# A change to a kernel

A Trainium2 kernel in raw Bass. Each change is traced through the code before it is run; then its result is given, and at the end why.

## The inputs

From the reference program:

~~~python
D_MODEL = 1024
BATCH = 1
SEQ = 256
DEPTH = 2
DEC_BATCH = 8
DEC_SEQ = 4
PAST_LEN = 256
PAGE_SIZE = 128
N_A_LAYERS = DEPTH // 2
N_B_LAYERS = DEPTH - N_A_LAYERS
GDN_DK = 128
GDN_DV = 128
GDN_HEADS = D_MODEL // GDN_DK
GDN_QK = GDN_HEADS * GDN_DK
GDN_VW = GDN_HEADS * GDN_DV
GDN_CONV_CH = 2 * GDN_QK + GDN_VW
GDN_IN = GDN_CONV_CH + GDN_VW + 2 * GDN_HEADS
CONV_W = 4
GDN_CHUNK = 64
DIFF_HEADS = 8
DIFF_DH = D_MODEL // (2 * DIFF_HEADS)
ROPE_THETA = 10000.0
Q_BLOCK = 128
N_GROUPS = 4
EXP_PER_GROUP = 8
N_EXPERTS = N_GROUPS * EXP_PER_GROUP
D_FF_EXPERT = 512
TOP_K = 2
MOE_BLOCK = 128
EPS = 1e-6
kernel_name = 'yoco_gdn_diffattn_hmoe_step'
F32 = jnp.float32
~~~

The reference program's inputs, by name, type and shape:

~~~text
x_prompt: float32 [1, 256, 1024]
x_sample: float32 [8, 4, 1024]
state_delta: float32 [1, 8, 8, 128, 128]
state_conv: float32 [1, 8, 3, 3072]
cache_k: float32 [20, 128, 8, 128]
cache_v: float32 [20, 128, 8, 128]
page_table: int32 [8, 2]
norm_a: float32 [1, 1024]
w_in_a: float32 [1, 1024, 4112]
conv_w_a: float32 [1, 4, 3072]
a_log: float32 [1, 8]
dt_bias: float32 [1, 8]
onorm_a: float32 [1, 128]
w_out_a: float32 [1, 1024, 1024]
kv_norm: float32 [1024]
w_kv: float32 [1024, 2048]
norm_b: float32 [1, 1024]
w_q_b: float32 [1, 1024, 1024]
lam_b: float32 [1, 4, 64]
subln_b: float32 [1, 128]
w_out_b: float32 [1, 1024, 1024]
norm_m: float32 [2, 1024]
w_rg: float32 [2, 1024, 4]
b_rg: float32 [2, 4]
w_re: float32 [2, 1024, 32]
b_re: float32 [2, 32]
w_gate_e: float32 [2, 32, 1024, 512]
w_up_e: float32 [2, 32, 1024, 512]
w_down_e: float32 [2, 32, 512, 1024]
final_norm: float32 [1024]
~~~

## The kernel

This version passes the check below. Parts that the changes do not touch are left out, as marked.

~~~python
import math
from contextlib import ExitStack
import numpy as np
import concourse.bass as bass
from concourse import mybir
F32 = mybir.dt.float32
U32 = mybir.dt.uint32
I32 = mybir.dt.int32
ACT = mybir.ActivationFunctionType
ALU = mybir.AluOpType
AX = mybir.AxisListType
D_MODEL = 1024
SEQ = 256
DEC_BATCH = 8
# ... lines 15 to 20 left out
DK = 128
# ... lines 22 to 24 left out
DH = 64
# ... lines 26 to 32 left out
T_DEC = DEC_BATCH * DEC_SEQ
T_ALL = SEQ + T_DEC
# ... lines 35 to 96 left out
def gdn_phase(nc, m):
    ctx, sems = ExitStack(), []
    with ctx:
        def sb(name, shape, dt=F32):
            return ctx.enter_context(nc.sbuf_tensor(f"gdn_{name}", shape, dt))
# ... lines 102 to 104 left out
        NT, rows, H = TOK_TILES, TILE_ROWS, HEADS
        at = [slice(128 * t, 128 * t + rows[t]) for t in range(NT)]
        resid, ident, ones = m["resid"], m["ident"], m["ones"]
# ... lines 108 to 137 left out
        w_out = m["ring"][2][:].rearrange("p a n -> p (a n)").rearrange("p (h n) -> p h n", h=H)
# ... lines 139 to 180 left out
        oT = sb("oT", [128, 2, T_ALL])
# ... lines 182 to 199 left out
        B = [ctx.enter_context(nc.psum_tensor(f"gdn_bank{i}", [128, 512], F32)) for i in range(8)]
# ... lines 201 to 217 left out
        PAIRS = H // 2
# ... lines 219 to 246 left out
        def _(sp):
# ... lines 248 to 286 left out
            sp.dma_start(resid[0:128, 0, :], m["x_prompt"][0, at[0], :]).then_inc(s["x_in0"], 16)
            sp.dma_start(resid[0:128, 1, :], m["x_prompt"][0, at[1], :]).then_inc(s["x_in1"], 16)
            sp.dma_start(resid[0:T_DEC, 2, :], m["x_sample"].rearrange("b l d -> (b l) d")).then_inc(s["x_in2"], 16)
# ... lines 290 to 312 left out
            for p in range(PAIRS):
                if p == PAIRS - 1:
                    sp.wait_ge(s["proj"], 8 * PAIRS)
                    sp.dma_start(w_out[:, H - 2:], w_out_rows[:, H - 2:]).then_inc(s["wout_z_in"], 16)
# ... lines 317 to 325 left out
                if p == PAIRS - 2:
                    sp.wait_ge(s["proj"], 8 * PAIRS - 2)
                    sp.dma_start(w_out[:, 0:H - 2], w_out_rows[:, 0:H - 2]).then_inc(s["wout_in"], 16)
# ... lines 329 to 354 left out
            sp.wait_ge(s["out_made"], 5)
# ... lines 356 to 358 left out
        def _(pool):
# ... lines 360 to 374 left out
            def decay(p, a):
# ... lines 376 to 380 left out
                P.tensor_tensor(Sn[:, a], Sd[:, a], eLast[:, 2:, 2 * p + a:2 * p + a + 1].broadcast_to([128, DEC_BATCH, DK]), ALU.mult).then_inc(s["Sn_decayed"], 1)
            def spread(p, a):
# ... lines 383 to 385 left out
                P.tensor_tensor(uB[:, a], u[:, a, 2, :].unsqueeze(1).broadcast_to([128, 2, DK]),
                                row_seq.unsqueeze(2).broadcast_to([128, 2, DK]), ALU.mult).then_inc(s["uB_made"], 1)
            tails(0)
            for p in range(PAIRS):
                more = p + 1 < PAIRS
# ... lines 391 to 397 left out
        def _(act):
# ... lines 399 to 404 left out
            for t in range(NT):
# ... lines 406 to 409 left out
                A.activation(sq[0:r, :], resid[0:r, t, :], ACT.Square, accum_out=ss[0:r, t:t + 1]).then_inc(s["squares"], 1)
            act.wait_ge(s["squares"], NT + 1)
            A.activation(ss[:, :], ss[:, :], ACT.Sqrt, scale=1.0 / D_MODEL, bias=small[:, 0:1]).then_inc(s["roots"], 1)
# ... lines 413 to 442 left out
            def logs(p):
                for a in range(2):
                    act.wait_ge(s["sums2"], 2 * p + a + 1)
                    A.activation(rn[:, a, :], sum_bank(p, a)[:, 0:T_ALL], ACT.Ln, bias=small[:, 0:1]).then_inc(s["logs2"], 1)
            def head_logs(p):
                if p == 0:
                    act.wait_ge(s["tiny_set"], 1)
                for a in range(2):
# ... lines 451 to 453 left out
                    A.activation(osum[:, a, :], YB[a][:, 0:T_ALL], ACT.Ln, scale=1.0 / DK, bias=small[:, 1:2]).then_inc(s["olog"], 1)
            def roots(p):
                act.wait_ge(s["logs2"], 2 * p + 2)
                for a in range(2):
                    A.activation(rn[:, a], rn[:, a], ACT.Exp, scale=-0.5).then_inc(s["roots2"], 1)
            def head_roots(p):
                act.wait_ge(s["olog"], 2 * p + 2)
                A.activation(osum[:], osum[:], ACT.Exp, scale=-0.5).then_inc(s["oroot"], 1)
            def decays(p):
                for a in range(2):
                    act.wait_ge(s["D_in"], 2 * p + a + 1)
                    A.activation(D[:, a, 0:256], D[:, a, 0:256], ACT.Exp).then_inc(s["D_made"], 1)
                    A.activation(D[0:T_DEC, a, 256:], D[0:T_DEC, a, 256:], ACT.Exp).then_inc(s["D_made"], 1)
                for a in range(2):
# ... lines 468 to 471 left out
                    A.activation(eGB[:, a, :], rows_b[:, 0, a, :], ACT.Exp).then_inc(s["eGB_made"], 1)
            def turned(p):
                for a in range(2):
# ... lines 475 to 478 left out
                    for t in range(2):
                        kt, vt = YB[a][:, 256 * t:256 * t + 128], YB[a][:, 256 * t + 128:256 * t + 256]
                        A.activation(vb[:, a, t, :], vt, ACT.Copy, scale=beta[:, t, h:h + 1]).then_inc(s["kv_kept"], 1)
                        A.activation(kg[:, a, t, :], kt, ACT.Copy, scale=beG[:, t, h:h + 1]).then_inc(s["kv_kept"], 1)
                        A.activation(kd[:, a, t, :], kt, ACT.Copy, scale=eL[:, t, h:h + 1]).then_inc(s["kv_kept"], 1)
                act.wait_ge(s["kv_T"], 3 * p + 3)
                for a in range(2):
                    h = 2 * p + a
                    kt, vt = CB[0][0:T_DEC, 256 * a:256 * a + 128], CB[0][0:T_DEC, 256 * a + 128:256 * a + 256]
                    for dst, src, by in ((vb, vt, beta), (kg, kt, beG)):
                        A.activation(dst[0:T_DEC, a, 2, :], src, ACT.Copy, scale=by[0:T_DEC, 2, h:h + 1]).then_inc(s["kv_kept"], 1)
                    if h == 0:
                        act.wait_ge(s["eLr_made"], 1)
                    A.activation(kd[:, a, 2, :], CB[0][:, 256 * a:256 * a + 128], ACT.Copy, scale=eLr[:, h:h + 1]).then_inc(s["kv_kept"], 1)
# ... lines 493 to 506 left out
            A.activation(gt[:], gt[:], ACT.Exp).then_inc(s["exp_out"], 1)
            A.activation(beta[:], beta[:], ACT.Exp).then_inc(s["exp_out"], 1)
            A.activation(ab_bias[:, 0, :], ab_bias[:, 0, :], ACT.Exp).then_inc(s["exp_out"], 1)
            evacuate(0, 2)
            act.wait_ge(s["soft_in"], 1)
            A.activation(gt[:], gt[:], ACT.Ln).then_inc(s["soft_out"], 1)
# ... lines 513 to 515 left out
            A.activation(eG[:], G[:], ACT.Exp).then_inc(s["decays_out"], 1)
            A.activation(eL[:], eL[:], ACT.Exp).then_inc(s["decays_out"], 1)
            A.activation(eLast[:], eLast[:], ACT.Exp).then_inc(s["decays_out"], 1)
# ... lines 519 to 531 left out
            for p in range(PAIRS):
                more = p + 1 < PAIRS
# ... lines 534 to 566 left out
        def _(dve):
# ... lines 568 to 575 left out
            V.memset(small[:, 1:2], EPS * EPS * DK).then_inc(s["tiny_set"], 1)
# ... lines 577 to 582 left out
            for t in range(NT):
                for j in range(2):
                    dve.wait_ge(s["xT_made"], 2 * t + (j + 1 if t < 2 else 2))
                    bank, w = (PB, NB, YB)[t], rows[t]
                    V.tensor_tensor(xT[:, 4 * j:4 * j + 4, at[t]], bank[j][:, 0:4 * w].rearrange("p (k r) -> p k r", k=4),
                                    gain[:, 4 * j:4 * j + 4].unsqueeze(2).broadcast_to([128, 4, w]), ALU.mult).then_inc(s["xT_kept"], 1)
            dve.wait_ge(s["roots"], 1)
            link(V.reciprocal(ss[:, :], ss[:, :]))
            for t in range(NT):
                r = rows[t]
                V.tensor_scalar(rdiag[0:r, at[t]], ident[0:r, 0:r], ss[0:r, t:t + 1], None, ALU.mult).then_inc(s["diag_made"], 1)
# ... lines 594 to 596 left out
            for j in range(2):
                v = xT[:, 4 * j:4 * j + 4, :]
                dve.wait_ge((s["raw_half"], s["proj"])[j], 1)
                V.tensor_tensor(v, v, rB[:].unsqueeze(1).broadcast_to([128, 4, T_ALL]), ALU.mult).then_inc(s["xT_scaled"], 1)
# ... lines 601 to 625 left out
            V.tensor_tensor(decg[:], g[0:T_DEC, 2, :].unsqueeze(1).broadcast_to([T_DEC, DEC_BATCH, H]),
                            dec_seq[0:T_DEC, :].unsqueeze(2).broadcast_to([T_DEC, DEC_BATCH, H]), ALU.mult).then_inc(s["gates_made"], 1)
# ... lines 628 to 671 left out
            def product(p, a):
# ... lines 673 to 676 left out
                V.tensor_tensor(KQD[:, a], NB[a][:, :].rearrange("p (t x i) -> p t x i", t=2, x=2),
                                D[:, a, 0:256].rearrange("p (t i) -> p t i", t=2).unsqueeze(2).broadcast_to([128, 2, 2, 128]), ALU.mult).then_inc(s["kqd_made"], 1)
# ... lines 679 to 697 left out
            def mask(p, n):
# ... lines 699 to 702 left out
                V.tensor_tensor(M[:, n % 2].rearrange("p a t i -> p (a t) i"), KQD[:, :, :, 0, :].rearrange("p a t i -> p (a t) i"),
                                levels[:, n, :].unsqueeze(1).broadcast_to([128, 4, 128]), ALU.mult).then_inc(s["masked"], 1)
# ... lines 705 to 715 left out
            def kept_last(p):
                dve.wait_ge(s["oroot"], p + 1)
                V.tensor_tensor(ozT[:, 2 * p:2 * p + 2, :], osum[:], oT[:], ALU.mult).then_inc(s["oz_made"], 1)
# ... lines 719 to 763 left out
            for p in range(PAIRS):
                more = p + 1 < PAIRS
# ... lines 766 to 782 left out
                for a in range(2):
                    V.scalar_tensor_tensor(osum[:, a, :], kbq[:, a, 1, :], EPS * DK * DK, kbq[:, a, 1, :], ALU.mult, ALU.mult).then_inc(s["cq_made"], 1)
# ... lines 785 to 817 left out
                for a in range(2):
# ... lines 819 to 821 left out
                    V.tensor_copy(oT[:, a, :], CB[a][:, 0:T_ALL]).then_inc(s["oT_kept"], 1)
# ... lines 823 to 845 left out
            for n, i in enumerate(OUT_ORDER):
                t, j = divmod(i, 2)
                dve.wait_ge(s["out_made"], n + 1)
                if t < 2:
                    half = resid[:, t, 512 * j:512 * j + 512]
                    V.tensor_tensor(half, half, (YB[0], YB[1], CB[0], PB[1])[i][:, :], ALU.add).then_inc(s["out_kept"], 1)
                else:
                    for c in range(4):
                        cols = resid[0:T_DEC, 2, 256 * c:256 * c + 256]
                        V.tensor_tensor(cols, cols, PB[0][32 * c:32 * c + 32, 0:256], ALU.add).then_inc(s["out_kept"], 1)
            dve.wait_ge(s["out_kept"], 8)
        @block.tensor
        def _(pe):
            T = nc.tensor
            def keep_busy(count):
                for _ in range(count):
                    T.matmul(CB[1][:, 0:128], idle[:, :], idle[:, :], start=True, stop=True)
# ... lines 863 to 865 left out
            for t in range(NT):
# ... lines 867 to 874 left out
                keep_busy((4, 3, 6)[t])
# ... lines 876 to 902 left out
            def conv_rows(p):
                pe.wait_ge(s["st_loaded"], 32 * p + 32)
                for a in range(2):
                    for j in range(3):
                        last = T.transpose(NB[1][:, 28 * (3 * a + j):28 * (3 * a + j) + 28], st_in[0:28, j, 128 * a:128 * a + 128], ident[0:28, 0:28])
# ... lines 908 to 930 left out
            def out_part(i, heads, bank, first, final):
                t, j = divmod(i, 2)
                for n, h in enumerate(heads):
                    if t < 2:
                        last = T.matmul(bank[:, :], ozT[:, h, at[t]], w_out[:, h, 512 * j:512 * j + 512], start=(first and n == 0), stop=(final and n == len(heads) - 1))
                    else:
                        for c in range(4):
                            last = T.matmul(bank[32 * c:32 * c + 32, 0:256], ozT[:, h, at[2]], w_out[:, h, 256 * c:256 * c + 256], start=(first and n == 0), stop=(final and n == len(heads) - 1),
                                            tile_position=(0, 32 * c))
                return last
# ... lines 941 to 948 left out
            def share(i, half):
                return out_part(i, range(3 * half, 3 * half + 3), PB[i % 2], half == 0, half == 1 and i < 3)
            def chain(p):
                q, more = p + 1, p + 1 < PAIRS
                for a in range(2):
# ... lines 954 to 956 left out
                    for t in range(2):
                        T.transpose(YB[a][:, 256 * t:256 * t + 128], kT[:, a, at[t]], ident[:, :])
                        last = T.transpose(YB[a][:, 256 * t + 128:256 * t + 256], qkv[:, a, 2, at[t]], ident[:, :])
# ... lines 960 to 973 left out
                for a in range(2):
                    for g in range(4):
                        T.matmul(CB[0][32 * g:32 * g + 32, 256 * a:256 * a + 128], kT[:, a, at[2]], ident[:, :], start=True, stop=True, tile_position=(0, 32 * g))
                    last = T.transpose(CB[0][0:T_DEC, 256 * a + 128:256 * a + 256], qkv[:, a, 2, at[2]], ident[:, :])
# ... lines 978 to 982 left out
                for n in range(1, LEVELS):
# ... lines 984 to 998 left out
                    if n == 1 and more:
                        conv_rows(q)
                    fill(p, n, (1,))
                    if not more:
                        i, half = divmod(n - 1, 2)
                        if n == 1:
                            pe.wait_ge(s["oz_made"], PAIRS - 2)
                            pe.wait_ge(s["wout_in"], 16)
# ... lines 1007 to 1028 left out
                if more:
# ... lines 1030 to 1050 left out
                if not more:
# ... lines 1052 to 1063 left out
                if not more:
# ... lines 1065 to 1076 left out
                if more:
# ... lines 1078 to 1111 left out
            for t in range(NT):
                r = rows[t]
                last = T.transpose(YB[0][0:2 * H, at[t]], gb[0:r, t].rearrange("p x h -> p (x h)"), ident[0:r, 0:r])
# ... lines 1115 to 1128 left out
            for i in OUT_ORDER:
# ... lines 1130 to 1132 left out
                out_part(i, range(H - 2, H), bank, i < 3, True).then_inc(s["out_made"], 1)
            for _ in range(4):
                T.matmul(CB[1][:, 0:128], ident[:, :], ones[:, :], start=True, stop=True)
# ... lines 1136 to 1165 left out
def attn_phase(nc, m):
    ctx, sems = ExitStack(), []
    with ctx:
        def sb(name, shape, dt=F32):
            return ctx.enter_context(nc.sbuf_tensor(f"at_{name}", shape, dt))
# ... lines 1171 to 1173 left out
        NT, rows, H = TOK_TILES, TILE_ROWS, HEADS
        at = [slice(128 * t, 128 * t + rows[t]) for t in range(NT)]
        resid, ident, ones = m["resid"], m["ident"], m["ones"]
# ... lines 1177 to 1180 left out
        gains, subln, lam_in, pages = m["gains"], m["subln"], m["lam_in"], m["pages"]
# ... lines 1182 to 1196 left out
        o_ss = sb("o_ss", [128, 2, H])
        qkT = sb("qkT", [128, 2, 2, 256])
        o_junk = sb("o_junk", [128, 2, 128])
        oT = sb("oT", [128, H, T_ALL])
        XK = sb("XK", [128, 2, KT, T_ALL])
        o_t = q_t
# ... lines 1203 to 1208 left out
        w_out = flat[2].rearrange("p (h n) -> p h n", h=H)
        sq = Pu[:].rearrange("p u n -> p (u n)")[:, 0:1024]
        BB = [ctx.enter_context(nc.psum_tensor(f"at_pair{i}", [128, 2, 512], F32)) for i in range(2)]
        B = [BB[0][:, 0, :], BB[0][:, 1, :], BB[1][:, 0, :], BB[1][:, 1, :]]
        STEPS = DEC_BATCH // 2
        assert STEPS == H // 2
        B += [ctx.enter_context(nc.psum_tensor(f"at_bank{i}", [128, 512], F32)) for i in range(4, 8)]
        s = {n: sem(n) for n in (
            "squares roots inverse turns_made xT_made xT_kept lam_in lam_out kv_made kv_kept rotated q_rotated stored "
            "dT_made dT_kept QB_clear QB_made K0_in K1_in V_in KT_made KTd_kept KTa_kept S_made S_kept S_exp a_made aT_made aT_kept od_made od_kept "
            "rows_kept od_T od_sq od_sum od_log od_root od_done qk_T qkT_kept sc_made sc_kept sc_exp pa_made paT_made paT_kept o_made o_kept on_sq on_log on_root on_made onT_made onT_kept "
            "wout_in out_made out_kept v").split()}
        slot_in = m["attn_w"]
        outs = [(m["k_prompt"][0].rearrange("l h e -> l (h e)"), m["k_sample"].rearrange("b l h e -> (b l) (h e)")),
                (m["v_prompt"][0].rearrange("l h e -> l (h e)"), m["v_sample"].rearrange("b l h e -> (b l) (h e)"))]
# ... lines 1224 to 1230 stand in the diff
            m["attn_weights"](sp, (4, 5), slot_in)
            def keys(pair, b):
                for i in range(N_PAGES):
                    page = sp.value_load(pages[0:1, 4 * pair + 2 * b + i:4 * pair + 2 * b + i + 1], min_val=0, max_val=N_PHYS - 1)
                    sp.dma_start(Kc[:, b, i, :], caches[0][:, bass.ds(page, 1), :].rearrange("s o n -> s (o n)")).then_inc((s["K0_in"], s["K1_in"])[b], 16)
            def values(pair):
# ... lines 1237 to 1257 left out
            sp.dma_start(w_out, m["w_out_b"][0].rearrange("(h p) n -> p h n", p=128)).then_inc(s["wout_in"], 16)
            for pair in range(1, STEPS):
                if pair < STEPS - 1:
# ... lines 1261 to 1264 left out
                if pair < STEPS - 1:
# ... lines 1266 to 1268 left out
            sp.wait_ge(s["S_made"], STEPS)
            m["router_inputs"](sp, 1)
            m["prefetch"](sp, 1, (0, 2))
            sp.wait_ge(s["od_made"], STEPS)
# ... lines 1273 to 1275 left out
            sp.wait_ge(s["onT_kept"], 4)
# ... lines 1277 to 1282 left out
        def _(act):
            A = nc.scalar
            act.wait_ge(s["squares"], 1)
            for t in range(NT):
                r = rows[t]
                A.activation(sq[0:r, :], resid[0:r, t, :], ACT.Square, accum_out=ss[0:r, t:t + 1]).then_inc(s["squares"], 1)
                act.wait_ge(s["squares"], t + 2)
            A.activation(rstd[:, :], ss[:, :], ACT.Sqrt, scale=1.0 / D_MODEL, bias=m["eps"][:, 0:1]).then_inc(s["roots"], 1)
            A.preload_act_table_set("natural_log_exp_and_others")
            act.wait_ge(s["lam_in"], 1)
            A.activation(lam[:, 0:2], lam[:, 0:2], ACT.Exp).then_inc(s["lam_out"], 1)
            act.wait_ge(s["inverse"], 1)
            def v_kept(half, t, made):
                act.wait_ge(s["kv_made"], made)
                src = vbanks[t] if t < 2 else few
                A.activation(v_t[0:rows[t], t, 512 * half:512 * half + 512], src[0:rows[t], :], ACT.Copy, scale=rstd[0:rows[t], t:t + 1]).then_inc(s["kv_kept"], 1)
# ... lines 1299 to 1303 left out
            A.copy(qTd[:, :, :], B[4][:, 0:256].rearrange("p (h r) -> p h r", h=H)).then_inc(s["dT_kept"], 1)
            for b in range(2):
                A.copy(XK[:, b, :, PAST_LEN:], B[4][:, 256:512].rearrange("p (h r) -> p h r", h=H)).then_inc(s["dT_kept"], 1)
            v_kept(1, 0, 13)
            v_kept(1, 1, 14)
            def keys_kept(pair, b, j):
# ... lines 1310 to 1312 left out
                A.copy(XK[:, b, 2 * j:2 * j + 2, 0:PAST_LEN], turned_keys[1][:, :].rearrange("p (h r) -> p h r", h=2)).then_inc(s["KTa_kept"], 1)
            def sample_exp(pair):
                act.wait_ge(s["S_kept"], pair + 1)
                A.activation(P[:, :], P[:, :], ACT.Exp, bias=mx[:, 1:2], scale=DH ** -0.5, accum_out=sm[:, 0:1]).then_inc(s["S_exp"], 1)
# ... lines 1317 to 1320 left out
            def head_exp(i, u):
                act.wait_ge(s["sc_kept"], 2 * i + u + 1)
                for t in range(2):
                    for c in range(2):
                        lo = SCORES * c + 128 * t
                        n = 128 * (t + 1)
                        A.activation(Pu[:, u, lo:lo + n], Pu[:, u, lo:lo + n], ACT.Exp, bias=mxu[:, u, 2 * t + c:2 * t + c + 1],
                                     scale=DH ** -0.5, accum_out=smu[:, u, 2 * t + c:2 * t + c + 1]).then_inc(s["sc_exp"], 1)
            def weights_kept(i, u):
                act.wait_ge(s["paT_made"], 2 * i + u + 1)
                A.copy(aTu[:, u, :, :], BB[u][:, 1, 0:384].rearrange("p (j r) -> p j r", j=3)).then_inc(s["paT_kept"], 1)
            def head_out(i, u):
                h = 2 * i + u
                act.wait_ge(s["o_made"], 2 * i + 2)
                if h:
                    act.wait_ge(s["on_sq"], 2 * h)
# ... lines 1337 to 1342 stand in the diff
            turned(0, 1)
            keys_kept(0, 1, 1)
# ... lines 1345 to 1351 stand in the diff
                head_exp(i, 1)
                if more:
                    keys_kept(i + 1, 0, 3)
                    for u in range(2):
                        turned(i + 1, u)
                for u in range(2):
                    weights_kept(i, u)
                if more:
                    keys_kept(i + 1, 1, 1)
                    keys_kept(i + 1, 1, 3)
                else:
                    act.wait_ge(s["od_sum"], 1)
                    A.activation(rot[:, 0:256], S_bank[:, 0:256], ACT.Ln, scale=1.0 / DK, bias=m["eps"][:, 0:1]).then_inc(s["od_log"], 1)
                    act.wait_ge(s["od_log"], 1)
                    A.activation(rot[:, 0:256], rot[:, 0:256], ACT.Exp, scale=-0.5).then_inc(s["od_root"], 1)
# ... lines 1367 to 1379 stand in the diff
            st = {"n": 0}
            def link(ins):
                st["n"] += 1
                ins.then_inc(s["v"], 1)
                dve.wait_ge(s["v"], st["n"])
            V.memset(ss[:], 1.0).then_inc(s["squares"], 1)
            dve.wait_ge(m["attn_in"], 16 * 5)
            for x in range(2):
                for t in range(NT):
                    for j in range(2 if t < 2 else 1):
                        dve.wait_ge(s["xT_made"], 2 * t + j + 1)
                        w = 4 if t < 2 else KT
                        V.tensor_tensor(XK[:, x, 4 * j:4 * j + w, at[t]], B[2 * t + j][:, 0:w * rows[t]].rearrange("p (k r) -> p k r", k=w),
                                        gains[:, x, 4 * j:4 * j + w].unsqueeze(2).broadcast_to([128, w, rows[t]]), ALU.mult).then_inc(s["xT_kept"], 1)
# ... lines 1394 to 1400 left out
            for a, b in ((cosr, m["cos"]), (sinr, m["sin"])):
                V.tensor_tensor(a[:], b, rstd[:, :].unsqueeze(2).broadcast_to([128, NT, DH // 2]), ALU.mult).then_inc(s["turns_made"], 1)
# ... lines 1403 to 1407 left out
            link(V.tensor_scalar(subln[:, :], subln[:, :], 1.0 - LAM_INIT, None, ALU.mult))
            def rotate(half, dst, bank, t, lane):
# ... lines 1410 to 1412 left out
                c, sn = (a[0:r, t, :].unsqueeze(1).broadcast_to([r, G, DH // 2]) for a in (cosr, sinr))
# ... lines 1414 to 1448 left out
            def keys_kept(pair, b, j):
# ... lines 1450 to 1452 left out
                V.tensor_copy(XK[:, b, 2 * j:2 * j + 2, 0:PAST_LEN], turned_keys[0][:, :].rearrange("p (h r) -> p h r", h=2)).then_inc(s["KTd_kept"], 1)
# ... lines 1454 to 1475 left out
            def sample_out(pair):
                dve.wait_ge(s["od_T"], pair + 1)
                for b in range(2):
                    for f in range(2):
# ... lines 1480 to 1482 left out
                        V.tensor_copy(oT[:, 4 * f:4 * f + 4, first:first + DEC_SEQ], own).then_inc(s["od_kept"], 1)
            def scores(i, u):
# ... lines 1485 to 1488 left out
                link(V.tensor_tensor(v, BB[u][:, :, 0:SCORES], m["causal"][:, :].unsqueeze(1).broadcast_to([128, 2, SCORES]), ALU.add))
# ... lines 1490 to 1492 left out
            def weights(i, u):
# ... lines 1494 to 1496 left out
                    last = V.tensor_scalar(smu[:, u, 2 * t + 1:2 * t + 2], smu[:, u, 2 * t + 1:2 * t + 2], lam[:, 2:3], None, ALU.mult)
                link(last)
                parts = [(Pu[:, u, 128 * t:128 * t + 128 * (t + 1)], Pu[:, u, SCORES + 128 * t:SCORES + 128 * t + 128 * (t + 1)]) for t in range(2)]
                for t in range(2):
                    last = V.tensor_scalar(parts[t][1], parts[t][1], smu[:, u, 2 * t + 1:2 * t + 2], None, ALU.mult)
                link(last)
# ... lines 1503 to 1508 stand in the diff
            for i in range(STEPS):
                more = i < STEPS - 1
                sample_scores(i)
                scores(i, 0)
                sample_weights(i)
                if more:
# ... lines 1515 to 1517 left out
                if more:
                    keys_kept(i + 1, 0, 2)
                for u in range(2):
                    weights(i, u)
                sample_rows(i)
                if more:
                    keys_kept(i + 1, 1, 0)
# ... lines 1525 to 1542 stand in the diff
                    V.tensor_tensor(resid[:, t, 512 * j:512 * j + 512], resid[:, t, 512 * j:512 * j + 512], out_banks[2 * t + j][:, :], ALU.add).then_inc(s["out_kept"], 1)
            dve.wait_ge(s["out_kept"], 8)
        @block.tensor
        def _(pe):
            T = nc.tensor
            for t in range(NT):
                xv = resid[0:rows[t], t, :].rearrange("p (c k) -> p k c", k=KT)
                for k in range(KT):
                    bank, col = (B[2 * t + k // 4], 128 * (k % 4)) if t < 2 else (B[4], T_DEC * k)
                    last = T.transpose(bank[:, col:col + rows[t]], xv[:, k, :], ident[0:rows[t], 0:rows[t]])
# ... lines 1553 to 1585 left out
            for col, src in ((0, q_t), (256, k_t)):
                for h in range(H):
                    last = T.transpose(B[4][:, col + 32 * h:col + 32 * h + 32], src[0:T_DEC, 2, 128 * h:128 * h + 128], ident[0:T_DEC, 0:T_DEC])
            last.then_inc(s["dT_made"], 1)
            project(1, 1)
            def keep_busy(bank, col, count):
                for _ in range(count):
                    T.matmul(bank[:, col:col + 128], ident[:, :], ones[:, :], start=True, stop=True)
            def turn_keys(pair, b, j):
                pe.wait_ge((s["K0_in"], s["K1_in"])[b], 32 * pair + 32)
                if pair or b or j > 1:
                    pe.wait_ge((s["KTd_kept"], s["KTa_kept"])[j % 2], 4 * pair + 2 * b + j // 2)
                for h in range(2):
                    for i in range(N_PAGES):
                        last = T.transpose(turned_keys[j % 2][:, 256 * h + 128 * i:256 * h + 128 * i + 128],
                                           Kc[:, b, i, 128 * (2 * j + h):128 * (2 * j + h) + 128], ident[:, :])
                last.then_inc(s["KT_made"], 1)
            def sample_scores(pair):
                pe.wait_ge(s["KTd_kept"], 4 * pair + 4)
                pe.wait_ge(s["KTa_kept"], 4 * pair + 4)
# ... lines 1606 to 1621 left out
            def sample_values(pair):
                pe.wait_ge(s["aT_kept"], 2 * pair + 2)
                pe.wait_ge(s["V_in"], 64 * pair + 64)
                if pair:
                    pe.wait_ge(s["o_kept"], 2 * pair)
# ... lines 1627 to 1634 left out
            def sample_out(pair):
                pe.wait_ge(s["rows_kept"], pair + 1)
                for j in range(4):
                    last = T.transpose(S_bank[:, 128 * j:128 * j + 128], rot[:, 128 * j:128 * j + 128], ident[:, :])
                last.then_inc(s["od_T"], 1)
            def turn(i, u):
# ... lines 1641 to 1643 left out
                for j, src in enumerate((q_t, k_t)):
                    for t in range(2):
                        last = T.transpose(BB[u][:, 0, 256 * j + 128 * t:256 * j + 128 * t + 128], src[:, t, 128 * h:128 * h + 128], ident[:, :])
# ... lines 1647 to 1658 left out
            def weights_turned(i, u):
                pe.wait_ge(s["pa_made"], 2 * i + u + 1)
                for j, lo in enumerate((0, 128, 256)):
                    last = T.transpose(BB[u][:, 1, 128 * j:128 * j + 128], Pu[:, u, lo:lo + 128], ident[:, :])
                last.then_inc(s["paT_made"], 1)
            def head_out(i, u):
                h = 2 * i + u
                pe.wait_ge(s["paT_kept"], h + 1)
                e, c = slice(128 * h, 128 * h + 128), 256 * u
# ... lines 1668 to 1673 stand in the diff
                turn_keys(0, 0, j)
            pe.wait_ge(s["q_rotated"], 6)
            turn(0, 0)
            for j in range(2, 4):
                turn_keys(0, 0, j)
            pe.wait_ge(s["kv_kept"], 6)
# ... lines 1680 to 1682 left out
            for i in range(STEPS):
                more = i < STEPS - 1
                sample_scores(i)
                for u in range(2):
                    scores(i, u)
                if more:
# ... lines 1689 to 1695 stand in the diff
                        turn_keys(i + 1, 0, j)
# ... lines 1697 to 1706 stand in the diff
                sample_out(i)
# ... lines 1708 to 1737 stand in the diff
def moe_phase(nc, m, layer):
    ctx, sems = ExitStack(), []
    with ctx:
        def sb(name, shape, dt=F32):
            return ctx.enter_context(nc.sbuf_tensor(f"moe{layer}_{name}", shape, dt))
        def pb(name, shape, dt=F32):
            return ctx.enter_context(nc.psum_tensor(f"moe{layer}_{name}", shape, dt))
# ... lines 1745 to 1748 left out
        at = [slice(128 * t, 128 * t + rows[t]) for t in range(NT)]
        resid, ident, ones = m["resid"], m["ident"], m["ones"]
# ... lines 1751 to 1769 left out
        both = sb("both", [128, NT, N_EXPERTS])
# ... lines 1771 to 1869 left out
        def _(sp):
# ... lines 1871 to 1931 left out
            if layer == LAYERS - 1:
                for i in range(4):
                    t, h = divmod(i, 2)
                    sp.wait_ge(s["fin_normed"], i + 1)
                    sp.dma_start(m["y_prompt"][0, 128 * t:128 * t + 128, 512 * h:512 * h + 512], resid[:, t, 512 * h:512 * h + 512]).then_inc(s["stored"], 16)
                sp.wait_ge(s["stored"], 16 * 5)
        @block.gpsimd
        def _(pool):
            P = nc.gpsimd
            pool.wait_ge(m["router_in"][layer], 16 * 5)
            P.tensor_tensor(w_router[:, :, :], w_router[:, :, :], norm_T[:, :].unsqueeze(2).broadcast_to([128, KT, N_GROUPS + N_EXPERTS]), ALU.mult).then_inc(s["folded"], 1)
# ... lines 1943 to 1972 left out
            if layer == LAYERS - 1:
# ... lines 1974 to 1976 left out
                P.tensor_tensor(fin_few, resid[0:T_DEC, 2, :], fin_gain[0:T_DEC, :], ALU.mult).then_inc(s["few_gained"], 1)
        @block.scalar
        def _(act):
            A = nc.scalar
            act.wait_ge(s["ss_cleared"], 1)
            for t in range(NT):
# ... lines 1983 to 1985 left out
                A.activation(xn[1 + t % 2][0:r, :], resid[0:r, t, :], ACT.Square, accum_out=ss[0:r, t:t + 1]).then_inc(s["squares"], 1)
            act.wait_ge(s["squares"], NT)
            A.activation(rstd[:, :], ss[:, :], ACT.Sqrt, scale=1.0 / D_MODEL, bias=m["eps"][:, 0:1]).then_inc(s["roots"], 1)
            act.wait_ge(s["inverse"], 1)
            for t in NORM_ORDER:
# ... lines 1991 to 1993 left out
                A.activation(by_tile(xn[t][0:r, :]), strided(resid[0:r, t, :]), ACT.Copy, scale=rstd[0:r, t:t + 1]).then_inc(s["normed"], 1)
            act.wait_ge(s["gdiff"], 1)
            A.activation(gexp[:], gexp[:], ACT.Exp).then_inc(s["gexped"], 1)
            act.wait_ge(s["tdiff"], 1)
            A.activation(ratio[:], ratio[:], ACT.Exp).then_inc(s["texped"], 1)
            def rows_kept(g):
                act.wait_ge(s["gx_T"], g + 1)
                for k in range(4, KT):
                    last = A.activation(xgT[:, k, :], ps_x[:, 1, k - 4, :], ACT.Copy, scale=norm_T[:, k:k + 1])
# ... lines 2003 to 2036 left out
            if layer == LAYERS - 1:
                A.activation(fin_early[:, :], m["eps"][:, 0:1], ACT.Sqrt)
                act.wait_ge(s["fin_cleared"], 1)
                for i, (h, t, added) in enumerate(((0, 0, 1), (0, 1, 2), (0, 2, 4), (1, 2, 6), (1, 0, 7), (1, 1, 8))):
                    r = rows[t]
                    act.wait_ge(s["summed"], 8 * LAST + added)
                    A.activation(slots[0:r, 8, 512 * i:512 * i + 512], resid[0:r, t, 512 * h:512 * h + 512], ACT.Square, accum_out=fin_ss[0:r, h, t:t + 1]).then_inc(s["half_squares"], 1)
                act.wait_ge(s["means"], 1)
                A.activation(fin_rstd[:, :], fin_mean[:, :], ACT.Sqrt, scale=1.0 / D_MODEL, bias=m["eps"][:, 0:1]).then_inc(s["fin_roots"], 1)
                act.wait_ge(s["fin_inverse"], 1)
                act.wait_ge(s["few_gained"], 1)
                A.activation(fin_few, fin_few, ACT.Copy, scale=fin_rstd[0:T_DEC, 2:3]).then_inc(s["few_normed"], 1)
# ... lines 2049 to 2051 left out
        def _(dve):
# ... lines 2053 to 2078 left out
            def bc(a, k):
                return a.unsqueeze(2).broadcast_to([128, NT, k])
            def over_tiles(a, k):
                return a.unsqueeze(1).broadcast_to([128, NT, k])
# ... lines 2083 to 2109 left out
            V.tensor_tensor(sel0[2].rearrange("p (e r) -> p e r", e=2), low[:, :].unsqueeze(1).broadcast_to([128, 2, SLOTS]),
                            pos0[:, 2].unsqueeze(2).broadcast_to([128, 2, SLOTS]), ALU.is_equal).then_inc(s["sel0_made"], 1)
# ... lines 2112 to 2167 left out
            def rows_kept(g, made=s["gx_T"]):
                dve.wait_ge(made, g + 1)
                V.tensor_tensor(xgT[:, 0:4, :], ps_x[:, 0], norm_T[:, 0:4].unsqueeze(2).broadcast_to([128, 4, 128]), ALU.mult).then_inc(s["gx0_kept"], 1)
# ... lines 2171 to 2267 left out
        def _(pe):
# ... lines 2269 to 2286 left out
            def keep_busy(count):
                for _ in range(count):
                    T.matmul(ps_gate[:, 0:128], ident[:, :], ones[:, :], start=True, stop=True)
# ... lines 2290 to 2479 left out
def decoder_step(nc, m, shapes):
    m["xn_dram"] = nc.dram_tensor("xn_rows", (T_ALL, D_MODEL), F32, kind="Internal").ap()
    m["decay_rows"] = nc.dram_tensor("decay_rows", (2, HEADS, T_ALL), F32, kind="Internal").ap()
    with ExitStack() as ctx:
        def sb(name, shape):
            return ctx.enter_context(nc.sbuf_tensor(name, shape, F32))
# ... lines 2486 to 2495 left out
        m["resid"] = nc.alloc_sbuf_tensor_at("resid", [128, TOK_TILES, D_MODEL], F32, offset=SBUF_START)
# ... lines 2497 to 2542 left out
        def attn_inputs(eng):
# ... lines 2544 to 2547 left out
            eng.dma_start(m["subln"], m["subln_b"].rearrange("a v -> v a")).then_inc(done, 16)
# ... lines 2549 to 2586 left out
~~~

## The check

Each version is built for the chip and then run in the instruction-level simulator with its race detector on. The run must end, and the outputs must be finite and agree with the reference within bounds. A version can fail by a data race, a semaphore race, a deadlock, NaN or inf, wrong values, a read of memory that it has not written, or a refusal by the build. The simulator fills memory that was never written with NaN and refuses most reads of bytes that still belong to an earlier tile.

## Change 1, to the kernel above

~~~diff
--- before.py
+++ after.py
@@ -1224,7 +1224,10 @@
         caches = [m["cache_k"].rearrange("n s h e -> s n (h e)"), m["cache_v"].rearrange("n s h e -> s n (h e)")]
         kbanks, vbanks, qbanks, few = (B[5], B[6]), (B[7], B[2]), (B[1], B[0]), B[3]
         turned_keys, S_bank, V_bank = (B[4], B[5]), B[6], B[7]
-        out_banks = (B[5], B[7], B[6], B[0])
+        out_banks = (B[5], B[4], B[6], B[7])
+        few_out = B[3]
+        turned_out = {(0, 0): B[4], (1, 0): B[5], (0, 1): B[0], (1, 1): B[2]}
+        EARLY = H // 2
         block = ctx.enter_context(nc.Block())
         @block.sync
         def _(sp):
@@ -1337,6 +1340,9 @@
                 for t in range(2):
                     A.activation(o_junk[:, t, :], V_bank[:, 256 * u + 128 * t:256 * u + 128 * t + 128], ACT.Square, accum_out=o_ss[:, t, h:h + 1]).then_inc(s["on_sq"], 1)
                 A.copy(o_t[:, 0:2, 128 * h:128 * h + 128], V_bank[:, 256 * u:256 * u + 256].rearrange("p (t e) -> p t e", t=2)).then_inc(s["o_kept"], 1)
+            def rows_turned(t, j):
+                act.wait_ge(s["onT_made"], 2 * j + t + 1)
+                A.activation(oT[:, 4 * j:4 * j + 4, at[t]], turned_out[t, j][:, :].rearrange("p (h r) -> p h r", h=4), ACT.Copy, scale=subln[:, 0:1]).then_inc(s["onT_kept"], 1)
             keys_kept(0, 0, 1)
             turned(0, 0)
             keys_kept(0, 0, 3)
@@ -1345,7 +1351,15 @@
             keys_kept(0, 1, 3)
             for i in range(STEPS):
                 more = i < STEPS - 1
+                if i == 2:
+                    act.wait_ge(s["on_sq"], 2 * EARLY)
+                    A.activation(o_ss[:, :, 0:EARLY], o_ss[:, :, 0:EARLY], ACT.Ln, scale=1.0 / DK, bias=m["eps"][:, 0:1]).then_inc(s["on_log"], 1)
+                    act.wait_ge(s["on_log"], 1)
+                    A.activation(o_ss[:, :, 0:EARLY], o_ss[:, :, 0:EARLY], ACT.Exp, scale=-0.5).then_inc(s["on_root"], 1)
                 sample_exp(i)
+                if not more:
+                    for t in range(2):
+                        rows_turned(t, 0)
                 head_exp(i, 0)
                 if more:
                     keys_kept(i + 1, 0, 1)
@@ -1367,13 +1381,11 @@
                 for u in range(2):
                     head_out(i, u)
             act.wait_ge(s["on_sq"], 2 * H)
-            A.activation(o_ss[:, :, :], o_ss[:, :, :], ACT.Ln, scale=1.0 / DK, bias=m["eps"][:, 0:1]).then_inc(s["on_log"], 1)
-            act.wait_ge(s["on_log"], 1)
-            A.activation(o_ss[:, :, :], o_ss[:, :, :], ACT.Exp, scale=-0.5).then_inc(s["on_root"], 1)
+            A.activation(o_ss[:, :, EARLY:], o_ss[:, :, EARLY:], ACT.Ln, scale=1.0 / DK, bias=m["eps"][:, 0:1]).then_inc(s["on_log"], 1)
+            act.wait_ge(s["on_log"], 2)
+            A.activation(o_ss[:, :, EARLY:], o_ss[:, :, EARLY:], ACT.Exp, scale=-0.5).then_inc(s["on_root"], 1)
             for t in range(2):
-                for j in range(2):
-                    act.wait_ge(s["onT_made"], 2 * t + j + 1)
-                    A.activation(oT[:, 4 * j:4 * j + 4, at[t]], B[2 * t + j][:, :].rearrange("p (h r) -> p h r", h=4), ACT.Copy, scale=subln[:, 0:1]).then_inc(s["onT_kept"], 1)
+                rows_turned(t, 1)
         @block.vector
         def _(dve):
             V = nc.vector
@@ -1503,6 +1515,12 @@
                 for t in range(2):
                     last = V.scalar_tensor_tensor(parts[t][0], parts[t][0], smu[:, u, 2 * t:2 * t + 1], parts[t][1], ALU.mult, ALU.add)
                 last.then_inc(s["pa_made"], 1)
+            def heads_normed(j):
+                dve.wait_ge(s["o_kept"], EARLY * (j + 1))
+                dve.wait_ge(s["on_root"], j + 1)
+                for t in range(2):
+                    v = o_t[:, t, 512 * j:512 * j + 512].rearrange("p (h e) -> p h e", h=EARLY)
+                    V.tensor_tensor(v, v, o_ss[:, t, EARLY * j:EARLY * j + EARLY].unsqueeze(2).broadcast_to([128, EARLY, 128]), ALU.mult).then_inc(s["on_made"], 1)
             for b in range(2):
                 for j in (0, 2):
                     keys_kept(0, b, j)
@@ -1525,18 +1543,16 @@
                 sample_out(i)
                 if more:
                     keys_kept(i + 1, 1, 2)
+                if i == 2:
+                    heads_normed(0)
             dve.wait_ge(s["od_kept"], 4 * STEPS)
             V.tensor_tensor(rot2[:, 0:256].rearrange("p (h r) -> p h r", h=H), oT[:, :, SEQ:], oT[:, :, SEQ:], ALU.mult).then_inc(s["od_sq"], 1)
             dve.wait_ge(s["od_root"], 1)
             V.scalar_tensor_tensor(oT[:, :, SEQ:], rot[:, 0:256].rearrange("p (h r) -> p h r", h=H), subln[:, 0:1], oT[:, :, SEQ:], ALU.mult, ALU.mult).then_inc(s["od_done"], 1)
-            dve.wait_ge(s["o_kept"], H)
-            dve.wait_ge(s["on_root"], 1)
-            for t in range(2):
-                v = o_t[:, t, :].rearrange("p (h e) -> p h e", h=H)
-                V.tensor_tensor(v, v, o_ss[:, t, :].unsqueeze(2).broadcast_to([128, H, 128]), ALU.mult).then_inc(s["on_made"], 1)
+            heads_normed(1)
             dve.wait_ge(s["out_made"], 1)
             for g in range(4):
-                V.tensor_tensor(resid[0:T_DEC, 2, 256 * g:256 * g + 256], resid[0:T_DEC, 2, 256 * g:256 * g + 256], B[4][32 * g:32 * g + 32, 0:256], ALU.add).then_inc(s["out_kept"], 1)
+                V.tensor_tensor(resid[0:T_DEC, 2, 256 * g:256 * g + 256], resid[0:T_DEC, 2, 256 * g:256 * g + 256], few_out[32 * g:32 * g + 32, 0:256], ALU.add).then_inc(s["out_kept"], 1)
             for t in range(2):
                 for j in range(2):
                     dve.wait_ge(s["out_made"], 2 * t + j + 2)
@@ -1668,6 +1684,15 @@
                 T.matmul(V_bank[:, c:c + 128], aTu[:, u, 0, :], v_t[:, 0, e], start=True, stop=True)
                 T.matmul(V_bank[:, c + 128:c + 256], aTu[:, u, 1, :], v_t[:, 0, e], start=True, stop=False)
                 T.matmul(V_bank[:, c + 128:c + 256], aTu[:, u, 2, :], v_t[:, 1, e], start=False, stop=True).then_inc(s["o_made"], 1)
+            def turn_out(t, j):
+                pe.wait_ge(s["on_made"], 2 * j + t + 1)
+                for h in range(4):
+                    last = T.transpose(turned_out[t, j][:, 128 * h:128 * h + 128], o_t[:, t, 128 * (4 * j + h):128 * (4 * j + h) + 128], ident[:, :])
+                last.then_inc(s["onT_made"], 1)
+            def out_part(t, j, heads):
+                for h in heads:
+                    last = T.matmul(out_banks[2 * t + j][:, :], oT[:, h, at[t]], w_out[:, h, 512 * j:512 * j + 512], start=(h == 0), stop=(h == H - 1))
+                return last
             pe.wait_ge(s["dT_kept"], 3)
             pe.wait_ge(s["rotated"], 5)
             for j in range(2):
@@ -1689,7 +1714,11 @@
                     for j in range(2):
                         turn_keys(i + 1, 0, j)
                 else:
-                    keep_busy(B[5], 0, 8)
+                    pe.wait_ge(s["KTd_kept"], 4 * STEPS)
+                    pe.wait_ge(s["KTa_kept"], 4 * STEPS)
+                    for t in range(2):
+                        turn_out(t, 0)
+                    keep_busy(B[7], 0, 6)
                 sample_turned(i)
                 if more:
                     for j in range(2, 4):
@@ -1697,10 +1726,14 @@
                     for u in range(2):
                         turn(i + 1, u)
                 else:
-                    keep_busy(B[5], 0, 8)
+                    pe.wait_ge(s["wout_in"], 16)
+                    pe.wait_ge(s["onT_kept"], 2)
+                    out_part(0, 0, (0, 1))
                 sample_values(i)
                 for u in range(2):
                     weights_turned(i, u)
+                    if not more and u == 0:
+                        out_part(0, 0, (2, 3))
                 if more:
                     for j in range(2):
                         turn_keys(i + 1, 1, j)
@@ -1708,30 +1741,27 @@
                 if more:
                     for j in range(2, 4):
                         turn_keys(i + 1, 1, j)
+                if not more:
+                    out_part(0, 1, (0,))
                 for u in range(2):
                     head_out(i, u)
             pe.wait_ge(s["od_sq"], 1)
             T.matmul(S_bank[:, 0:256], ones[:, :], rot2[:, 0:256], start=True, stop=True).then_inc(s["od_sum"], 1)
-            keep_busy(B[1], 0, 8)
+            out_part(0, 1, (1, 2, 3))
             pe.wait_ge(s["od_done"], 1)
-            pe.wait_ge(s["wout_in"], 16)
             for h in range(H):
                 for g in range(4):
-                    last = T.matmul(B[4][32 * g:32 * g + 32, 0:256], oT[:, h, at[2]], w_out[:, h, 256 * g:256 * g + 256], start=(h == 0), stop=(h == H - 1),
+                    last = T.matmul(few_out[32 * g:32 * g + 32, 0:256], oT[:, h, at[2]], w_out[:, h, 256 * g:256 * g + 256], start=(h == 0), stop=(h == H - 1),
                                     tile_position=(0, 32 * g))
             last.then_inc(s["out_made"], 1)
             for t in range(2):
-                pe.wait_ge(s["on_made"], t + 1)
-                for j in range(2):
-                    for h in range(4):
-                        last = T.transpose(B[2 * t + j][:, 128 * h:128 * h + 128], o_t[:, t, 128 * (4 * j + h):128 * (4 * j + h) + 128], ident[:, :])
-                    last.then_inc(s["onT_made"], 1)
-            for t in range(2):
-                pe.wait_ge(s["onT_kept"], 2 * t + 2)
-                for j in range(2):
-                    for h in range(H):
-                        last = T.matmul(out_banks[2 * t + j][:, :], oT[:, h, at[t]], w_out[:, h, 512 * j:512 * j + 512], start=(h == 0), stop=(h == H - 1))
-                    last.then_inc(s["out_made"], 1)
+                turn_out(t, 1)
+            pe.wait_ge(s["onT_kept"], 3)
+            for j in range(2):
+                out_part(0, j, range(EARLY, H)).then_inc(s["out_made"], 1)
+            pe.wait_ge(s["onT_kept"], 4)
+            for j in range(2):
+                out_part(1, j, range(H)).then_inc(s["out_made"], 1)
             keep_busy(B[1], 0, 4)
     nc.clear_and_free_semaphores(sems)
     nc.all_engine_barrier(sem_only=True)
~~~

### Trace

1. The diff, in order.
- Banks: `out_banks` becomes B5, B4, B6, B7; `few_out` is B3; `turned_out` is B4, B5 for j=0 and B0, B2 for j=1; `EARLY` = 4.
- ACT: `rows_turned` moves PSUM to oT and raises onT_kept. An early Ln/Exp over o_ss heads 0-3 runs at i=2, `rows_turned(t, 0)` at i=3, and the tail handles heads 4-7.
- DVE: `heads_normed(0)` at the end of i=2, `heads_normed(1)` in the tail; the few-row add reads B3.
- PE: `turn_out` and `out_part` are added. At i=3 two KT waits, two `turn_out`s and `keep_busy(B[7], 0, 6)` replace `keep_busy(B[5], 0, 8)`. Partial projections replace two other fillers, the wait on wout_in moves forward, and the tail is reordered.

2. Early statistics. ACT at i=2 waits `on_sq >= 2 * EARLY` = 8. Each head gives two increments, so heads 0-3 (i=0, 1) give exactly 8. Ln raises on_log to 1, it is waited on, and Exp raises on_root to 1. The tail waits on_sq 16, then on_log 2, and raises on_root to 2. Later squares write columns 4-7 of o_ss, disjoint from 0:4. This closes.

3. `heads_normed(0)` waits o_kept >= 4 and on_root >= 1, then scales o_t[:, t, 0:512] and raises on_made to 1 and 2. Is q_t, which o_t aliases, still needed there? The columns hold heads 0-3, and ACT's copies of those same heads have already overwritten the query. View: 512 columns as 4 heads of 128, with o_ss broadcast [128, 4, 128]; legal. `heads_normed(1)` waits o_kept 8 and on_root 2, and raises on_made to 3 and 4.

4. Early transposes at i=3. B4 and B5 held keys. DVE and ACT each do four `keys_kept` per pair, so 4 * STEPS = 16 is reached by the calls made at i=2. PE waits for both counts. `turn_out(0,0)` waits on_made 1 and writes B4; `turn_out(1,0)` waits on_made 2 and writes B5. onT_made becomes 1, 2, matching `2 * j + t + 1` in `rows_turned`.

5. Could this deadlock? on_made 2 comes from the end of DVE's i=2, which needs only on_root 1, raised at the start of ACT's i=2. At i=3 ACT runs `sample_exp(3)`, fed by `sample_scores(3)`, which PE issues before `turn_out`. ACT then waits onT_made, which PE raises without needing `head_exp(3, 0)`. No cycle is visible.

6. The replacement filler `keep_busy(B[7], 0, 6)` writes V_bank columns 0:128. Who last used V_bank? PE's `head_out(2, u)` wrote all 512 columns at the end of i=2. ACT's `head_out(2, u)` waits `act.wait_ge(s["o_made"], 2 * i + 2)` = 6, then reads V_bank with two Squares and an `A.copy` that raises o_kept. For u=0, t=0 the Square reads columns 0:128 exactly, and the copy reads 0:256. What makes PE wait for those reads?

7. PE's printed waits between its `head_out(2, 1)` and the filler:
- `sample_scores(3)`: KTd_kept and KTa_kept >= 16.
- The else branch: the same two counts again.
- `turn_out(0,0)`, `turn_out(1,0)`: on_made 1 and 2.

ACT's last contribution to KTa_kept is `keys_kept(i + 1, 1, 3)` at i=2, which stands before its `head_out(i, u)` loop. It therefore says nothing about those reads. on_made 2 requires o_kept >= 4, met by heads 0-3 at i=1; heads 4 and 5 need 5 and 6. on_root 1 is earlier still. DVE's `sample_out(2)` depends on od_T, from PE's `sample_out(2)`, issued before PE's `head_out(2, 0)`. None of these follows ACT's reads of heads 4 and 5.

8. Is there a later wait that would cover them? `sample_values(3)` has `pe.wait_ge(s["o_kept"], 2 * pair)` = 6, the guard for V_bank. It stands after the filler: the order is `turn_out`, `keep_busy(B[7], 0, 6)`, `sample_turned(3)`, `out_part(0, 0, (0, 1))`, `sample_values(3)`. `onT_kept` >= 2 would also imply that ACT had passed `head_out(2, u)`, but it too is waited on after the filler. The rest of `sample_scores` and the body of PE's `scores` are left out; their known outputs are S_bank and BB[u], so a wait there on o_kept 6 is not implied by what is printed.

9. Consequence. PE writes B7 while ACT may still be squaring or copying head 4. The Trainium skill's PSUM page says a TensorE write and a ScalarE read of one bank and quadrant at once is a collision, even on disjoint columns. A write before the read would also replace head 4's output with `ident.T @ ones`. Being long after in time is not an ordering.

10. Accumulation groups. Part (0,0) goes to B5 after onT_kept 2, so ACT has read both B4 and B5. Heads 0, 1 come before `sample_values`, 2, 3 after the first `weights_turned`, and 4-7 in the tail. `start=(h == 0)` fires once and `stop` at h=7. Part (0,1) in B4 does likewise with heads 0, then 1-3, then 4-7. The attention work printed in between lands in B0, B1, B2, B3, B6 and B7, so neither group's bits are cleared.

11. B3 for the few rows: weights of head 7 were turned there, and `pe.wait_ge(s["paT_kept"], h + 1)` = 8 covers ACT's read. `turn_out(t, 1)` writes B0 and B2, last used by pair 3's scores; DVE consumed them before the weights gave pa_made, which PE waited on. It reads o_t after on_made 3 and 4.

12. Part (1,0) uses B6: od_sum was read by ACT's Ln, then od_log, od_root and od_done, waited on by PE. Part (1,1) uses B7: on_made 4 follows o_kept 8, and the copies follow ACT's squares with on_root 2 behind on_sq 16. These two banks are safe in the tail.

13. Tail counts: onT_kept 3 covers oT heads 4-7 of t=0 and 4 those of t=1. out_made goes few rows 1, then 2, 3, 4, 5, matching `2 * t + j + 2`. DVE adds B5, B4, B6, B7 in that order, as PE writes them. `subln` reaches ACT ordered through DVE's on_made and PE's onT_made.

14. Weighing. Values, counts, groups and liveness close. One access does not: the six filler matmuls into B7 at i=3 precede both waits named in step 8, either of which would order them after ACT's reads of heads 4 and 5. The missing edge exists on every schedule; a hidden wait in `sample_scores` or `scores` is the remaining doubt. The forecast is a data race on PSUM bank B7.

Verdict before the run: it fails with a data race (chance of passing: 17 in 100).

### Result

The version failed with a data race.

~~~text
PsumBankConflict: PSUM bank conflict (core 0): PE WRITE(at_bank7) and the earlier Activation READ(at_bank7) both use PSUM bank 7, partitions 0-31, and nothing orders them: the earlier instruction is Activation instruction #504 and engine PE is only synchronized with Activation instructions through #498.
Prior Instruction I-6929 : ACT TensorCopy out=[dt.float32@at_q_set+640:[[3072, 128], [1024, 2], [1, 128]]] in=[dt.float32@at_bank7_set+256:[[512, 128], [1, 256]]]  update:S[at_o_kept]++1
Current Instruction I-8149 :  PE Matmult out=[dt.float32@at_bank7_set:[[512, 128], [1, 128]]] in=[dt.float32@consts_50_set+128:[[1372, 128], [1, 128]], dt.float32@consts_50_set:[[1372, 128], [1, 128]]] start_tensor_calc=True stop_tensor_calc=True tile_size=(128, 128) tile_position=(0, 0) 
~~~

## Trying a fix

Steps 6 to 8 found this. Activation #504 is head 5's copy out of `V_bank`, columns 256 to 511; #498 is the preceding `keys_kept`, PE's last ordering. I-8149 is the filler in `B[7]`. It needs `o_kept` at 6 first, without moving banks.

~~~diff
--- before.py
+++ after.py
@@ -1719,4 +1719,5 @@
                     for t in range(2):
                         turn_out(t, 0)
+                    pe.wait_ge(s["o_kept"], 2 * i)
                     keep_busy(B[7], 0, 6)
                 sample_turned(i)
~~~

At i = 3 the count 6 is reached by head 5's copy, which follows all four squares and both copies of that pair on ACT. Those need only `o_made` 6, raised by PE earlier, so no cycle arises. `sample_values(3)` already waits for the same count, and increments 7 and 8 come after later PE work. The other reused banks recount as ordered; a second conflict in left-out lines is the remaining risk. Chance of passing: 88 in 100.

The patched version passed the check.

The run confirms that this one wait closes the conflict and that no second fault hid behind it; the patched version was not run on a chip. It cures the fault and keeps the filler in B7, giving up only the overlap of the filler with ACT's last reads of that bank. "Those need only `o_made` 6" is false: `on_sq` is waited on too, raised by ACT's own squares. The sixth increment's copy follows one copy, not "both copies".

## Why change 1 failed

The rule, from the message and the Trainium skill's PSUM page, goes by bank and quadrant, not by column. Before the change the filler wrote B5, whose ACT readers `sample_scores` covers with KTa_kept 16. For B7 the program gave a chip no edge either: overlap would raise PSUM_COLLISION, and a filler before head 4's read would corrupt it. How often the timing allows that is not run.

The trace in hindsight. The forecast was right. Steps 6 to 8 decided it. False in part is step 9, "replace head 4's output": the filler writes columns 0:128, head 4's t=0 half only; 128:256 stays. Step 7's "on_root 1 is earlier still" is false against o_kept 4: ACT raises on_root 1 at the start of i=2, after head 3's copy at i=1. It still comes before the reads of heads 4 and 5, so the forecast stands. Step 5's "needs only on_root 1" leaves out o_kept 4, which step 7 counts, and DVE's own earlier work at i=2, such as `sample_out(2)` with its wait on od_T. The result settles the doubt about a hidden wait in `sample_scores` or `scores`: there was none that covered these reads. Step 10 listed only printed work; the body of `sample_values`, left out in part, also runs while the group in B5 is open. The patched version bears out in the simulator that the groups are intact.

To carry over. When a matmul, a dummy one included, is moved to another PSUM bank, find the last reads and writes of that bank and quadrant on other engines and check that PE has waited for them before the matmul, not only before the bank's next real use; disjoint columns do not help.
